# A change to a kernel

A Trainium2 kernel in Tile. Each change is traced through the code before it is run; then its result is given, and at the end why.

## The inputs

From the reference program:

~~~python
D_MODEL = 1024
BATCH = 1
SEQ = 1024
DEPTH = 1
HEAD_DIM = 64
NSA_HEADS = 8
NSA_KV_GROUPS = 2
NSA_WIDTH = NSA_HEADS * HEAD_DIM
CMP_STRIDE = 16
CMP_BLOCK = 2 * CMP_STRIDE
CMP_HIDDEN = 128
SLC_BLOCK = 64
SLC_TOPN = 16
NSA_WINDOW = 512
SLC_QUERY_BLOCK = 64
SWA_HEADS = 4
SWA_KV_HEADS = 2
SWA_WIDTH = SWA_HEADS * HEAD_DIM
SWA_WINDOW = 128
RWKV_HEADS = 4
RWKV_WIDTH = RWKV_HEADS * HEAD_DIM
DECAY_LORA = 64
ICLR_LORA = 64
VRES_LORA = 32
RWKV_SHIFT_WIDTH = 3 * RWKV_WIDTH + DECAY_LORA + ICLR_LORA
N_BRANCHES = 3
QUERY_BLOCK = 128
NORM_EPS = 1e-6
GN_EPS = 64e-5
NEG_INF = -1e30
FORCE = 1e9
F32 = jnp.float32
N_IN = sum(size for _, size in IN_SEGMENTS)
kernel_name = "hybrid_nsa_swa_rwkv7_gated_parallel"
_first_inputs = setup_inputs
_narrow_inputs = setup_inputs
~~~

The reference program's inputs, by name, type and shape:

~~~text
x: float32 [1, 1024, 1024]
norm_g: float32 [1, 1024]
w_in: float32 [1, 1024, 6808]
b_merge: float32 [1, 3, 1024]
cmp_pe_k: float32 [1, 32, 64]
cmp_w1_k: float32 [1, 2048, 128]
cmp_w2_k: float32 [1, 128, 64]
cmp_pe_v: float32 [1, 32, 64]
cmp_w1_v: float32 [1, 2048, 128]
cmp_w2_v: float32 [1, 128, 64]
swa_sinks: float32 [1, 4]
rwkv_mu: float32 [1, 896]
rwkv_w0: float32 [1, 256]
rwkv_w2: float32 [1, 64, 256]
rwkv_a0: float32 [1, 256]
rwkv_a2: float32 [1, 64, 256]
rwkv_k_k: float32 [1, 256]
rwkv_k_a: float32 [1, 256]
rwkv_r_k: float32 [1, 4, 64]
rwkv_ln_w: float32 [1, 256]
rwkv_ln_b: float32 [1, 256]
rwkv_v0: float32 [0, 256]
rwkv_v1: float32 [0, 256, 32]
rwkv_v2: float32 [0, 32, 256]
proj_a: float32 [1, 512, 1024]
proj_b: float32 [1, 256, 1024]
proj_c: float32 [1, 256, 1024]
w_out: float32 [1, 1024, 1024]
final_g: float32 [1024]
~~~

## The kernel

This version passes the check below. Parts that the changes do not touch are left out, as marked.

~~~python
import math
from contextlib import ExitStack
import concourse.bass as bass
import concourse.tile as tile
from concourse import mybir
from concourse._compat import with_exitstack
from concourse.masks import make_identity
F32 = mybir.dt.float32
F32R = mybir.dt.float32r
BF16 = mybir.dt.bfloat16
AF = mybir.ActivationFunctionType
OP = mybir.AluOpType
AX = mybir.AxisListType
PSUM = bass.MemoryType.PSUM
P = 128
T = 1024
D = 1024
KT = D // P
NH = 512
NB = T // P
CH = 64
NCH = T // CH
HB = CH // 2
G_LORA = (2400, 2400)
G_KK = (1000, 1500)
G_GM = (1390, 840)
G_BK = (600, 600)
G_UV = (190, 280)
G_INV = (15000, 16500)
G_P1 = (1680, 2800)
G_CH = (640, 1040)
G_GN = (2500, 3250)
G_V, G_CM = 13000, 2880
G_Q, G_SCORE, G_OWN, G_FIRST, G_LAST = (1510, 90, 1110), (500, 950, 950), 390, (780, 1390, 1330), (1000, 1140, 700)
TB, LATE = 6, 4
CP = 1
WR, WB = 512, 2
G_0, WP, PSP = 0, 1, 0
START = "x:0 wa:0-2 x:1 wa:2-8 k0:0-2 x:2 k0:2-8 x:3 z6 x:4 x:5 x:6 x:7"
SE = 0
RQ = 512
ORDER = (0, 1, 2, 3, 4, 5, 6, 7)
PB, NMB, LAG = 6, 4, 6
NEG = -1e30
LINE = 64
NORM_EPS = 1e-6
GN_EPS = 64e-5
DEC = math.exp(-0.5)
OFF = dict(a_q=0, kv_cmp=512, kv_slc=768, kv_win=1024, gate=1280, a_z=1304, b_q=1816,
           b_kv=2072, b_z=2328, c_shift=2584, c_z=3480, merge=3736)
W_TILES, W_COLS = {}, []
def _tile(name, *ranges):
    W_TILES[name] = len(W_COLS)
    W_COLS.append(ranges)
# ... lines 55 to 76 left out
V_COLS = [(OFF["kv_slc"] + 128, 64), (OFF["kv_win"] + 128, 64),
          (OFF["kv_slc"] + 192, 64), (OFF["kv_win"] + 192, 64),
          (OFF["b_kv"] + 128, 128), (OFF["gate"], 24)]
NV = sum(n for _, n in V_COLS)
VSET = {("slc", 0): 0, ("win", 0): 1, ("slc", 1): 2, ("win", 1): 3, ("b", 0): 4, ("b", 1): 5}
VEC = dict(norm_g=0, b_merge=8, mu_wa=32, mu_r=33, mu_k=35, mu_v=37, w0=39, a0=41, k_k=43,
           k_a=45, r_k=47, ln_w=49, ln_b=51)
NVEC = 53
class Stream:
    def __init__(self):
        self.tasks = []
        self.open = False
        self.due = 0.0
    def add(self, *gens):
        self.tasks += gens
    def run(self, ns):
        self.due += ns
        while self.due > 0 and self.tasks:
            self.open = True
            try:
                self.due -= next(self.tasks[0])
            except StopIteration:
                self.tasks.pop(0)
                self.open = False
    def first(self, *gens):
        i = int(self.open)
        self.tasks[i:i] = gens
    def need(self, *gens):
        while any(g in self.tasks for g in gens):
            dense(self.tasks.pop(0))
            self.open = False
    def finish(self):
        if self.open:
            dense(self.tasks.pop(0))
            self.open = False
    def drain(self):
        self.run(1e12)
def dense(gen):
    for _ in gen:
        pass
def lined(pool, cols, **kw):
    n = LINE // 4
    return pool.tile([P, (cols + n - 1) // n * n], F32, **kw)[:, 0:cols]
@with_exitstack
def trunk(ctx, tc, a, out):
    nc = tc.nc
    pe, act, dve, pool = nc.tensor, nc.scalar, nc.vector, nc.gpsimd
    cst = ctx.enter_context(tc.tile_pool(name="cst", bufs=1))
    edge = ctx.enter_context(tc.tile_pool(name="edge", bufs=1, side="right"))
    rowok = edge.tile([P, 8], F32, name="rowok")[:, 0:1]
    xh_stack = ctx.enter_context(ExitStack())
    xhp = xh_stack.enter_context(tc.tile_pool(name="xh", bufs=1, side="right"))
    wst = ctx.enter_context(tc.tile_pool(name="wst", bufs=2))
    pj_stack = ctx.enter_context(ExitStack())
    gst = pj_stack.enter_context(tc.tile_pool(name="gst", bufs=2))
    pj = pj_stack.enter_context(tc.tile_pool(name="pj", bufs=2, space=PSUM))
# ... lines 133 to 137 left out
    def col(name, i=0, t=vec):
        return t[:, VEC[name] + i:VEC[name] + i + 1]
    def split_w(src, n):
        hi, lo = wst.tile([P, n], F32R, name="wh"), wst.tile([P, n], F32R, name="wl")
        if not isinstance(src, list):
            src = [src[:, i:i + WR] for i in range(0, n, WR)]
        c1 = 0
        for piece in src:
            c = slice(c1, c1 + piece.shape[-1])
            c1 = c.stop
            load_w(wst.tile([P, WR], F32, name="wr", bufs=WB)[:, 0:piece.shape[-1]], piece, hi[:, c], lo[:, c])
        return hi, lo
    def load_w(raw, src, hi, lo):
        nc.sync.dma_start(raw, src)
        act.activation(hi, raw, AF.Copy)
        weng[0].tensor_sub(lo, raw, hi.bitcast(F32))
    weng = [dve]
    x_hi = xhp.tile([P, KT, T], F32R, name="x_hi")
    x_lo = xhp.tile([P, KT, T], F32R, name="x_lo")
    ident = cst.tile([P, P], F32, name="ident")
    make_identity(nc, ident)
    def mm3(ps, lhs, rhs, n):
        cost = max(107.0, ps.shape[-1] / 2.4)
        for k in range(n):
            lh, ll = lhs(k)
            rh, rl = rhs(k)
            pe.matmul(ps, lh, rh, start=k == 0, stop=False)
            yield cost
            pe.matmul(ps, lh, rl, start=False, stop=False)
            yield cost
            pe.matmul(ps, ll, rh, start=False, stop=k == n - 1)
            yield cost
    def weights(name):
        return [w.rearrange("p (k n) -> p k n", k=KT) for w in split_w(a["w"][W_TILES[name]], KT * P)]
    def product(hi, lo, ts, ps):
        return mm3(ps, lambda k: (hi[:, k], lo[:, k]), lambda k: (x_hi[:, k, ts], x_lo[:, k, ts]), KT)
    def project(name, evac, w=None):
        hi, lo = w or weights(name)
        for h in range(2):
            ts = slice(h * NH, (h + 1) * NH)
            ps = pj.tile([P, NH], F32, name="pj")
            yield from product(hi, lo, ts, ps)
            evac(h, ts, ps)
# ... lines 181 to 184 left out
    def zgate(i):
        def evac(h, ts, ps):
            t = gst.tile([P, NH], F32, name="gs")
            act.activation(t, ps, AF.Tanh, scale=0.5)
            dve.scalar_tensor_tensor(t, t, 1.0, ps, op0=OP.add, op1=OP.mult)
            nc.sync.dma_start(z_scr[i, :, ts], t)
        return f"z{i}", evac
    def mgate(br, m):
        def evac(h, ts, ps):
            t = gst.tile([P, NH], F32, name="gs")
            act.activation(t, ps, AF.Tanh, bias=col("b_merge", 8 * br + m, hvec), scale=0.5)
            nc.sync.dma_start(g_scr[br][m // 2][m % 2, :, ts], t)
        return f"m{br}{m}", evac
    fill = Stream()
# ... lines 199 to 201 left out
    dve.tensor_scalar(ovec, vec, -1.0, 1.0, op0=OP.mult, op1=OP.add)
    first = {}
    pj0_stack = ExitStack()
    pj0 = pj0_stack.enter_context(tc.tile_pool(name="pj0", bufs=1, space=PSUM))
    with tc.tile_pool(name="x0", bufs=1) as x0, tc.tile_pool(name="x0p", bufs=1, space=PSUM) as x0p:
        names, xrs = ("wa", "k0"), []
        ws = {n: [x0.tile([P, KT * P], F32R, name=f"w{i}{n}") for i in range(2)] for n in names}
        act.activation(lined(x0, 1, name="warm"), eps[:, 0:1], AF.Sqrt)
        for step in START.split():
            what, *c = step.split(":")
            if what == "x":
                xrs.append(x0.tile([P, D], F32, name="xr", bufs=6))
                nc.sync.dma_start(xrs[-1], a["x"][len(xrs) * P - P:len(xrs) * P])
            elif what in names:
                c0, c1 = [int(i) for i in c[0].split("-")]
                c = slice(c0 * P, c1 * P)
                load_w(x0.tile([P, (c1 - c0) * P], F32, name=f"raw{step}"), a["w"][W_TILES[what]][:, c], ws[what][0][:, c], ws[what][1][:, c])
            else:
                w6 = weights(what)
        for n in names:
            for h in range(2):
                first[n, h] = pj0.tile([P, NH], F32, name=f"p{n}{h}")
        def normalised(i):
            ts = slice(2 * i * P, 2 * i * P + 2 * P)
            for xr in xrs[2 * i:2 * i + 2]:
                ss = lined(x0, 2, name="ss", bufs=4)
                act.activation(x0.tile([P, D], F32, name="sq", bufs=2), xr, AF.Square, accum_out=ss[:, 0:1])
                act.activation(ss[:, 1:2], ss[:, 0:1], AF.Sqrt, bias=eps[:, 0:1], scale=1.0 / D)
                dve.reciprocal(ss[:, 1:2], ss[:, 1:2])
                dve.tensor_scalar(xr, xr, ss[:, 1:2], None, op0=OP.mult)
            for k2 in range(0, KT, 2):
                tr = x0p.tile([P, 2, 2, P], F32, name="tr", bufs=2)
                for j in range(2):
                    for b in range(2):
                        pe.transpose(tr[:, j, b], xrs[2 * i + b][:, (k2 + j) * P:(k2 + j + 1) * P], ident)
                for j in range(2):
                    k, t = k2 + j, tr[:, j].rearrange("p b t -> p (b t)")
                    act.activation(x_hi[:, k, ts], t, AF.Copy, scale=col("norm_g", k))
                    dve.scalar_tensor_tensor(x_lo[:, k, ts], t, col("norm_g", k), x_hi[:, k, ts].bitcast(F32),
                                             op0=OP.mult, op1=OP.subtract)
        def begun(i):
            h, o = divmod(i, 2)
            ts = slice(2 * i * P, 2 * i * P + 2 * P)
            for k in range(KT):
                for n in names:
                    ps = first[n, h][:, 2 * o * P:2 * o * P + 2 * P]
                    hi, lo = [w[:, k * P:(k + 1) * P] for w in ws[n]]
                    pe.matmul(ps, hi, x_hi[:, k, ts], start=k == 0, stop=False, skip_group_check=True)
                    pe.matmul(ps, lo, x_hi[:, k, ts], start=False, stop=False, skip_group_check=True)
                    pe.matmul(ps, hi, x_lo[:, k, ts], start=False, stop=k == KT - 1, skip_group_check=True)
        fill.add(project(*zgate(6), w6))
        normalised(0)
        for i in range(4):
            if i < 3:
                normalised(i + 1)
            begun(i)
            if i == 1:
                fill.run(5000)
    identb = cst.tile([P, P], BF16, name="identb")
    pool.tensor_copy(identb, ident)
    blk1 = cst.tile([P, P], F32R, name="blk1")
    with tc.tile_pool(name="blk", bufs=1) as bp:
        blk0 = bp.tile([P, P], F32, name="blk0")
        pool.memset(blk0, 0.0)
        pool.memset(blk0[0:64, 0:64], 1.0)
        pool.memset(blk0[64:128, 64:128], 1.0)
        pool.tensor_copy(blk1, blk0)
    caus = cst.tile([P, P], BF16, name="caus")
    pool.memset(caus, 0.0)
    pool.affine_select(caus, caus, pattern=[[-1, P]], compare_op=OP.is_ge, fill=NEG, base=0,
                       channel_multiplier=1)
    cmpm = cst.tile([P, NB, 64], BF16, name="cmpm")
    pool.memset(cmpm, 0.0)
    pool.affine_select(cmpm, cmpm, pattern=[[P, NB], [-16, 64]], compare_op=OP.is_ge, fill=NEG, base=-31,
                       channel_multiplier=1)
    seen = cst.tile([P, P], F32, name="seen")
    pool.memset(seen, 1.0)
    pool.affine_select(seen, seen, pattern=[[-1, P]], compare_op=OP.is_ge, fill=0.0, base=0, channel_multiplier=1)
    seen = seen.bitcast(mybir.dt.uint32)
    pool.memset(rowok, 1.0)
    pool.affine_select(rowok, rowok, pattern=[[0, 1]], compare_op=OP.is_ge, fill=0.0, base=-31,
                       channel_multiplier=1)
    fill.add(*[project(*zgate(i)) for i in (7, 4, 5, 0, 1, 2, 3)])
    fill.add(*[project(*mgate(b, m)) for b in (2, 0, 1) for m in range(8)])
    rwkv(tc, a, first, pj0_stack, ident, blk1, vec, hvec, ovec, eps, col, project, fill, y_scr, z_scr)
    weng[0] = (dve, pool)[WP]
    attention(tc, a, gst, ident, identb, caus, seen, cmpm, rowok, project, mm3, x_hi, x_lo, fill, o_scr)
    fill.drain()
    weng[0] = dve
# ... lines 291 to 293 left out
def rwkv(tc, a, first, pj0_stack, ident, blk1, vec, hvec, ovec, eps, col, project, fill, y_scr, z_scr):
    nc = tc.nc
    pe, act, dve, pool = nc.tensor, nc.scalar, nc.vector, nc.gpsimd
    with ExitStack() as st:
        big = st.enter_context(tc.tile_pool(name="rk", bufs=1))
        tmp = st.enter_context(tc.tile_pool(name="rkt", bufs=1))
        def t4(name):
            return tmp.tile([P, T], F32R if name in ("hi", "lo") else F32, name=name, tag="t4", bufs=9)
        def head_sums(ps, hi, lo):
            pe.matmul(ps, blk1, hi, start=True, stop=False)
            pe.matmul(ps, blk1, lo, start=False, stop=True)
        def lower(i, lo, x, hi):
            (dve, pool)[SE >> i & 1].tensor_sub(lo, x, hi.bitcast(F32))
        gmask = big.tile([P, 2, CH], F32, name="gmask")
# ... lines 308 to 312 left out
        keep = big.tile([P, NCH, CH], BF16, name="keep")
        pool.memset(keep, 1.0)
        pool.memset(keep[:, :, 0:1], 0.0)
        wa2 = big.tile([P, 256], F32, name="wa2")
        nc.scalar.dma_start(wa2, a["wa2"])
        def shifted(name, mu, out_tile):
            z = lined(tmp, T + 1, name="z")
            pool.memset(z[:, 0:1], 0.0)
            def evac(h, ts, ps):
                act.activation(z[:, 1 + h * NH:1 + (h + 1) * NH], ps, AF.Copy, scale=col(*mu))
                dve.scalar_tensor_tensor(out_tile[:, ts], ps, col(*mu, ovec), z[:, ts], op0=OP.mult, op1=OP.add)
            if (name, 0) in first:
                for h in range(2):
                    evac(h, slice(h * NH, (h + 1) * NH), first[name, h])
            else:
                fill.finish()
                dense(project(name, evac))
        wa = big.tile([P, T], F32, name="wa")
        shifted("wa", ("mu_wa", 0), wa)
        act.activation(wa[0:64], wa[0:64], AF.Tanh)
        xk0 = t4("xk")
        shifted("k0", ("mu_k", 0), xk0)
        pj0_stack.close()
        ps_g = st.enter_context(tc.tile_pool(name="rkg", bufs=4, space=PSUM))
        ps_c = st.enter_context(tc.tile_pool(name="rkc", bufs=1, space=PSUM))
        def keys(p, xk):
            kk, sq = t4("kk"), t4("sq")
            hl = t4("hi")
            for h in range(2):
                ts = slice(h * NH, (h + 1) * NH)
                dve.tensor_scalar(kk[:, ts], xk[:, ts], col("k_k", p), None, op0=OP.mult)
                act.activation(sq[:, ts], kk[:, ts], AF.Square)
                act.activation(hl[:, 0:NH], sq[:, ts], AF.Copy)
                lower(0, hl[:, NH:], sq[:, ts], hl[:, 0:NH])
                ps = ps_g.tile([P, NH], F32, name="g")
                head_sums(ps, hl[:, 0:NH], hl[:, NH:])
                act.activation(sq[:, ts], ps, AF.Sqrt)
                fill.run(G_KK[p])
            for i in range(0, T, RQ):
                ts = slice(i, i + RQ)
                dve.tensor_scalar(sq[:, ts], sq[:, ts], 1e-12, None, op0=OP.max)
                dve.reciprocal(sq[:, ts], sq[:, ts])
                dve.tensor_mul(kk[:, ts], kk[:, ts], sq[:, ts])
            return xk, kk
        fill.run(G_0)
        for p in range(2):
            if p == 0:
                xk, kk = keys(0, xk0)
            slw, ai = t4("lora"), t4("lora")
            psl = [[ps_g.tile([P, NH], F32, name="g") for h in range(2)] for j in range(2)]
            for h in range(2):
                for j in range(2):
                    rs = slice(64 * j, 64 * j + 64)
                    pe.matmul(psl[j][h], wa2[rs, p * P:(p + 1) * P], wa[rs, h * NH:(h + 1) * NH], start=True, stop=True)
            for j, (o, b) in enumerate(((slw, "w0"), (ai, "a0"))):
                for h in range(2):
                    act.activation(o[:, h * NH:(h + 1) * NH], psl[j][h], AF.Tanh, bias=col(b, p, hvec), scale=0.5)
            dve.tensor_scalar(slw, slw, 0.5 * DEC, 0.5 * DEC, op0=OP.mult, op1=OP.add)
            cl = t4("cl")
            dve.tensor_tensor_scan(cl, keep.rearrange("p c t -> p (c t)"), slw, 0.0, op0=OP.mult, op1=OP.add)
            dcum = t4("dcum")
            act.activation(dcum, cl, AF.Exp, scale=-1.0)
            act.activation(cl, cl, AF.Exp)
            dinv = cl
            fill.run(G_LORA[p])
            AR = big.tile([P, NCH, 2, CH], F32, name="AR")
            BK = big.tile([P, NCH, 2, CH], F32, name="BK")
            def c3(t):
                return t.rearrange("p (c t) -> p c t", t=CH)
            dve.tensor_mul(AR[:, :, 0, 1:], c3(kk)[:, :, 1:], c3(dcum)[:, :, 0:CH - 1])
            dve.tensor_copy(AR[:, :, 0, 0], c3(kk)[:, :, 0])
            dve.scalar_tensor_tensor(kk, ai, 1.0, kk, op0=OP.add, op1=OP.mult)
            dve.scalar_tensor_tensor(BK[:, :, 0], c3(kk), -0.5, c3(dinv), op0=OP.mult, op1=OP.mult)
            dve.tensor_scalar(ai, ai, -1.0, col("k_a", p, hvec), op0=OP.add, op1=OP.mult)
            dve.scalar_tensor_tensor(xk, ai, 1.0, xk, op0=OP.add, op1=OP.mult)
            dve.tensor_mul(BK[:, :, 1], c3(xk), c3(dinv))
            dchunk = big.tile([P, NCH], F32, name="dchunk")
            dve.tensor_copy(dchunk, c3(dcum)[:, :, CH - 1])
            xr = t4("xr")
            shifted(f"r{p}", ("mu_r", p), xr)
            dve.tensor_mul(AR[:, :, 1], c3(xr), c3(dcum))
            dve.scalar_tensor_tensor(xr, xr, col("r_k", p), xk, op0=OP.mult, op1=OP.mult)
            xrl, xrh = t4("lo"), t4("hi")
            act.activation(xrh, xr, AF.Copy)
            lower(1, xrl, xr, xrh)
            xv = tmp.tile([P, CH + T], F32, name="xv")
            pool.memset(xv[:, 0:CH], 0.0)
            shifted(f"v{p}", ("mu_v", p), xv[:, CH:])
            GM = big.tile([P, NCH, 2, 2, CH], F32, name="GM")
            for c0 in range(0, NCH, 4):
                psm = [ps_g.tile([P, 4, P], F32, name="g") for _ in range(2)]
                for c in range(4):
                    for h in range(2):
                        hs = slice(64 * h, 64 * h + 64)
                        pe.matmul(psm[h][:, c], BK[hs, c0 + c].rearrange("p j t -> p (j t)"),
                                  AR[hs, c0 + c].rearrange("p j t -> p (j t)"), start=True, stop=True)
                for h in range(2):
                    dve.tensor_tensor(GM[:, c0:c0 + 4, h].rearrange("p c j t -> p c (j t)"), psm[h],
                                      gmask.rearrange("p j t -> p (j t)").unsqueeze(1).to_broadcast([P, 4, P]),
                                      op=OP.mult)
                fill.run(G_GM[p])
            scr = tc.dram_tile([2, NCH, 2, HB, HB], F32, name=f"scr{p}")
            scr2 = tc.dram_tile([2, 2, NCH, 2, HB, HB], F32, name=f"scr2{p}")
            for b in range(2):
                nc.sync.dma_start(scr[b].rearrange("c h s t -> s (c h) t"),
                                  GM[b * HB:(b + 1) * HB, :, :, 0, b * HB:(b + 1) * HB].rearrange(
                                      "s c h t -> s (c h) t"))
            bonus = t4("bonus")
            for h in range(2):
                ts = slice(h * NH, (h + 1) * NH)
                ps = ps_g.tile([P, NH], F32, name="g")
                head_sums(ps, xrh[:, ts], xrl[:, ts])
                dve.tensor_mul(bonus[:, ts], ps, xv[:, CH + h * NH:CH + (h + 1) * NH])
            UV = big.tile([P, NCH, 2, 64], F32, name="UV")
            for c0 in range(0, NCH, 4):
                ps = ps_g.tile([P, 4, P], F32, name="g")
                for c in range(4):
                    pe.transpose(ps[:, c], xv[:, (c0 + c) * CH:(c0 + c) * CH + P], ident)
                act.activation(UV[64:128, c0:c0 + 4].rearrange("p c h v -> p c (h v)"), ps[64:128], AF.Copy)
                fill.run(G_UV[p])
            At = big.tile([CH, NCH, 2, 64], F32, name="At")
            for c8 in range(0, NCH, 8):
                ps = ps_g.tile([P, 8, 64], F32, name="g")
# ... lines 436 to 441 left out
                for c0 in range(c8, c8 + 8, 4):
                    ps = ps_g.tile([P, 4, P], F32, name="g")
                    for c in range(4):
                        pe.transpose(ps[0:CH, c], AR[:, c0 + c, 0], ident)
                    act.activation(At[:, c0:c0 + 4].rearrange("p c h k -> p c (h k)"), ps[0:CH], AF.Copy)
                fill.run(2 * G_UV[p])
            BKt = big.tile([P, NCH, P], F32, name="BKt")
            for c0 in range(0, NCH, 4):
                bs = t4("bs")[:, 0:8 * CH].rearrange("p (c t) -> p c t", c=4)
                dve.tensor_mul(bs, BK[:, c0:c0 + 4].rearrange("p c j t -> p c (j t)"),
                               dchunk[:, c0:c0 + 4].unsqueeze(2).to_broadcast([P, 4, 2 * CH]))
                fill.run(G_BK[p])
                ps = ps_g.tile([P, 4, P], F32, name="g")
                for c in range(4):
                    pe.transpose(ps[:, c], bs[:, c], ident)
                act.activation(BKt[:, c0:c0 + 4], ps, AF.Copy)
            IV = big.tile([P, NCH, 2, CH], F32, name="IV", tag="BK")
            IV = IV.rearrange("p c j t -> p (c j t)")
            AI = IV[0:64, 0:HB * HB].rearrange("p (s t) -> p s t", t=HB)
            TI = IV[0:64, HB * HB:].rearrange("p (s t) -> p s t", t=HB)
            nc.sync.dma_start(AI, scr.rearrange("b c h s t -> (b c h) s t"))
            dve.memset(TI, 0.0)
            dve.memset(IV[0:64, HB * HB::HB + 1], 1.0)
            pr = t4("pr")[0:64].rearrange("p (s t) -> p s t", t=HB)
            for j in range(HB - 1):
                n = HB - 1 - j
# ... lines 468 to 472 left out
            nc.sync.dma_start(scr2[1].rearrange("b c h s t -> (b c h) s t"), pr)
            T1 = t4("T1")[0:HB].rearrange("p (m t) -> p m t", t=HB)
            nc.sync.dma_start(T1, scr2[0, 0].rearrange("c h s t -> s (c h) t"))
            TT = big.tile([CH, 2 * NCH, CH], F32, name="TT")
            pool.memset(TT[HB:CH, :, 0:HB], 0.0)
            for b in range(2):
                nc.sync.dma_start(TT[b * HB:(b + 1) * HB, :, b * HB:(b + 1) * HB],
                                  scr2[1, b].rearrange("c h s t -> s (c h) t"))
            fill.run(G_INV[p])
            P1 = t4("P1")[0:CH, 0:NCH * HB].rearrange("p (m t) -> p m t", t=HB)
            for q in range(2):
                ps = ps_g.tile([P, NCH, HB], F32, name="g")
# ... lines 485 to 488 left out
                ps = ps_g.tile([P, NCH, HB], F32, name="g")
# ... lines 490 to 492 left out
                act.activation(TT[0:HB, q * NCH:(q + 1) * NCH, HB:CH], ps[0:HB], AF.Copy)
                fill.run(G_P1[p])
            TA = big.tile([CH, NCH, 2, 64], F32, name="TA", tag="BK")
            TAT = t4("TAT").rearrange("p (c t) -> p c t", t=CH)
            TB = [t4("TB").rearrange("p (c h t) -> p c h t", c=8, t=CH) for _ in range(2)]
# ... lines 498 to 500 left out
            S = t4("S").rearrange("p (c v) -> p c v", v=64)
            pss = []
            for c8 in range(0, NCH, 8):
                psN = ps_c.tile([P, 8, 64], F32, name="psN", bufs=2)
                pss.append(psN)
                psT = ps_g.tile([P, 8, CH], F32, name="g")
# ... lines 507 to 510 left out
                for c0 in range(c8, c8 + 8, 4):
                    psA = ps_g.tile([P, 4, 2, 64], F32, name="g")
                    psU = ps_g.tile([P, 4, 2, 64], F32, name="g")
# ... lines 514 to 519 left out
                    act.activation(UV[0:64, c0:c0 + 4], psU[CH:P], AF.Copy)
                    fill.run(G_BK[p])
                psB = ps_g.tile([P, 8, 64], F32, name="g")
                for c in range(c8, c8 + 8):
# ... lines 524 to 528 left out
                for c in range(c8, c8 + 8):
                    for h in range(2):
                        hs = slice(64 * h, 64 * h + 64)
                        pe.matmul(psN[hs, c - c8], BKt[:, c, hs], UV[:, c, h], start=c == c8, stop=False,
                                  skip_group_check=True)
                fill.run(G_BK[p])
            pool.memset(S[:, 0], 0.0)
            Sb = big.tile([P, NCH, 2, 64], F32, name="Sb", tag="At")
            pool.memset(Sb[0:64, :, 1], 0.0)
            pool.memset(Sb[64:128, :, 0], 0.0)
            for c in range(NCH - 1):
                ps = pss[c // 8][:, c % 8]
                if c > 0:
                    pe.matmul(ps, TB[c // 8][:, c % 8].rearrange("p h t -> p (h t)"), S[:, c], start=False, stop=True,
                              skip_group_check=True)
                dve.scalar_tensor_tensor(S[:, c + 1], S[:, c], dchunk[:, c:c + 1], ps, op0=OP.mult, op1=OP.add)
                fill.run(G_CH[p])
            y = t4("y")
            z = t4("oz")
            nc.sync.dma_start(z, z_scr[6 + p])
            for c8 in range(0, NCH, 8):
                for h in range(2):
                    hs = slice(64 * h, 64 * h + 64)
                    act.activation(Sb[hs, c8:c8 + 8, h], S[hs, c8:c8 + 8], AF.Copy)
                ps = ps_g.tile([P, 4, P], F32, name="g")
                for c in range(8):
                    hs = slice(64 * (c % 2), 64 * (c % 2) + 64)
                    pe.matmul(ps[hs, c // 2], TAT[:, c8 + c], Sb[:, c8 + c].rearrange("p h v -> p (h v)"),
                              start=c < 2, stop=True, skip_group_check=True)
                for j in range(2):
                    u = UV[0:64, c8 + j:c8 + 8:2].rearrange("p c h v -> p c (h v)")
                    dve.tensor_add(u, u, ps[64 * j:64 * j + 64])
                fill.run(G_CH[p])
                psy = ps_g.tile([P, 8, CH], F32, name="g")
                for c in range(c8, c8 + 8):
                    for h in range(2):
                        hs = slice(64 * h, 64 * h + 64)
                        pe.matmul(psy[hs, c - c8], UV[:, c, h], GM[:, c, h, 1], start=True, stop=False)
                        pe.matmul(psy[hs, c - c8], Sb[:, c, h], AR[:, c, 1], start=False, stop=True)
                act.activation(y[:, c8 * CH:(c8 + 8) * CH], psy.rearrange("p c t -> p (c t)"), AF.Copy)
                fill.run(G_CH[p])
            if p == 0:
                xk = t4("xk")
                shifted("k1", ("mu_k", 1), xk)
                later = keys(1, xk)
            for h in range(2):
                ts = slice(h * NH, (h + 1) * NH)
                ps = ps_g.tile([P, NH], F32, name="g")
                ys = t4("hi")
                act.activation(ys[:, NH:], y[:, ts], AF.Copy)
                lower(2, ys[:, 0:NH], y[:, ts], ys[:, NH:])
                head_sums(ps, ys[:, NH:], ys[:, 0:NH])
                dve.scalar_tensor_tensor(y[:, ts], ps, -1.0 / 64, y[:, ts], op0=OP.mult, op1=OP.add)
                ys, sq2 = t4("hi"), t4("sq")[:, 0:NH]
                act.activation(sq2, y[:, ts], AF.Square)
                act.activation(ys[:, NH:], sq2, AF.Copy)
                lower(3, ys[:, 0:NH], sq2, ys[:, NH:])
                fill.run(G_GN[p])
                ps = ps_g.tile([P, NH], F32, name="g")
                head_sums(ps, ys[:, NH:], ys[:, 0:NH])
                act.activation(sq2, ps, AF.Sqrt, bias=eps[:, 1:2], scale=1.0 / 64)
                for i in range(0, NH, min(NH, RQ)):
                    dve.reciprocal(sq2[:, i:i + RQ], sq2[:, i:i + RQ])
                dve.scalar_tensor_tensor(y[:, ts], y[:, ts], col("ln_w", p), sq2, op0=OP.mult, op1=OP.mult)
                dve.scalar_tensor_tensor(y[:, ts], y[:, ts], col("ln_b", p), bonus[:, ts], op0=OP.add, op1=OP.add)
                pool.tensor_mul(y[:, ts], y[:, ts], z[:, ts])
            nc.sync.dma_start(y_scr[p], y)
            if p == 0:
                xk, kk = later
def attention(tc, a, gst, ident, identb, caus, seen, cmpm, rowok, project, mm3, x_hi, x_lo, fill, o_scr):
    nc = tc.nc
    pe, act, dve, pool = nc.tensor, nc.scalar, nc.vector, nc.gpsimd
    with ExitStack() as st:
        qk = st.enter_context(tc.tile_pool(name="qk", bufs=1))
        kv = st.enter_context(tc.tile_pool(name="kv", bufs=1))
        def queries(name):
            q = [qk.tile([P, T], F32R, name="q", bufs=4) for _ in range(2)]
            def evac(h, ts, ps):
                for i in range(2):
                    own, oth = slice(64 * i, 64 * i + 64), slice(64 - 64 * i, 128 - 64 * i)
                    act.activation(q[i][own, ts], ps[own], AF.Copy, scale=0.125)
                    dve.scalar_tensor_tensor(q[i][oth, ts], ps[own], 0.125, q[i][own, ts].bitcast(F32), op0=OP.mult,
                                             op1=OP.subtract)
            return q, project(name, evac)
        def keys(name):
            k = [[qk.tile([P, T], F32R, name="k", bufs=4) for _ in range(2)] for _ in range(2)]
            def evac(h, ts, ps):
                for i in range(2):
                    own, oth = slice(64 * i, 64 * i + 64), slice(64 - 64 * i, 128 - 64 * i)
                    act.activation(k[i][0][own, ts], ps[own], AF.Copy)
                    for o in (own, oth):
                        dve.tensor_sub(k[i][1][o, ts], ps[own], k[i][0][own, ts].bitcast(F32))
                    act.activation(k[i][0][oth, ts], k[i][0][own, ts].bitcast(F32), AF.Copy)
            return k, project(name, evac)
        def qkeys(kname, *qnames):
            k, *gens = keys(kname)
            q = []
            for n in qnames:
                t, gen = queries(n)
                q += t
                gens.append(gen)
            fill.first(*gens)
            return k, q, gens
        V = kv.tile([P, NB, 6, 2, 64], F32R, name="V")
        gate = kv.tile([P, NB, 24], F32, name="gate")
        with tc.tile_pool(name="wv", bufs=1, side="right") as wvp, \
                tc.tile_pool(name="pjv", bufs=2, space=PSUM) as pjv:
            raw = wvp.tile([P, KT, NV], F32, name="raw")
            hi, lo = [wvp.tile([P, KT, (NV + 15) // 16 * 16], F32R, name=n)[:, :, 0:NV] for n in ("hi", "lo")]
# ... lines 638 to 642 left out
            kb, qb, gens = qkeys("kb", "qb0", "qb1")
            fill.run(G_V)
            for b in range(NB):
                bs = slice(b * P, (b + 1) * P)
                ps = pjv.tile([P, NH], F32, name="pjv")
# ... lines 648 to 653 left out
        ps_s = st.enter_context(tc.tile_pool(name="ps_s", bufs=3, space=PSUM))
        ps_o = st.enter_context(tc.tile_pool(name="ps_o", bufs=1, space=PSUM))
        kcc = kv.tile([P, 2, 2, 64], F32R, name="kcc")
        vcc = kv.tile([P, 2, 2, 64], F32R, name="vcc")
        with tc.tile_pool(name="cm", bufs=1, side="right") as cm:
            x2s = []
            for name, i in (("kc", 0), ("vc", 1)):
                x2 = cm.tile([P, 2, T + 32], F32, name="x2", bufs=2)
# ... lines 662 to 664 left out
                pec = cm.tile([P, 16], F32, name="pec", bufs=2)
                nc.sync.dma_start(pec, a["pe"][i])
                dve.tensor_copy(x2[:, 0, T:T + 32:2], pec)
                def evac(h, ts, ps):
                    for g in range(2):
                        hs = slice(64 * g, 64 * g + 64)
                        dve.tensor_copy(x2[0:64, g, ts], ps[hs])
                        u = slice(max(1, h * NH), (h + 1) * NH)
                        act.activation(x2[64:128, g, u.start - 1:u.stop - 1], x2[0:64, g, u], AF.Copy)
                fill.finish()
                dense(project(name, evac))
            fill.run(G_CM)
            for i in range(2):
                w1 = cm.tile([P, 16, P], F32, name="w1", bufs=2)
                nc.sync.dma_start(w1, a["w1"][i])
                w2 = cm.tile([P, 64], F32, name="w2", bufs=2)
                nc.sync.dma_start(w2, a["w2"][i])
                ph = ps_o.tile([P, 2, 65], F32, name="tr", bufs=2)
# ... lines 683 to 687 left out
                th = cm.tile([P, 2, 64], F32, name="cth")
                act.activation(th, ph[:, :, 0:64], AF.Tanh, bias=bias[:, 1:2], scale=0.5)
                hb = cm.tile([P, 2, 64], F32, name="hb")
                dve.tensor_scalar(hb, ph[:, :, 0:64], bias[:, 0:1], None, op0=OP.add)
                dve.scalar_tensor_tensor(hb, th, 1.0, hb, op0=OP.add, op1=OP.mult)
                fill.run(G_CM)
                po = ps_o.tile([P, 2, 64], F32, name="pv")
                if i == 0:
                    w2d = cm.tile([P, 2, 64], F32, name="w2d")
# ... lines 697 to 702 left out
                else:
                    hd = cm.tile([P, 2, 2, 64], F32, name="hd")
# ... lines 705 to 712 left out
        wk = st.enter_context(tc.tile_pool(name="wk", bufs=2))
        def mask(ps, m):
            pe.matmul(ps, identb, m, start=False, stop=True, skip_group_check=True)
        def emit(pv, i, qs):
            o = wk.tile([64, 4, P], F32, name="o")
            act.activation(o, pv[64:128], AF.Copy)
            dve.tensor_add(o, pv[0:64], o)
            nc.sync.dma_start(o_scr[i, :, :, qs].rearrange("h d q -> d h q"), o)
        late = []
        def flush(n):
            while len(late) > n:
                late.pop(0)()
        def products(pv, v, th, tl, start=False, stop=False):
            pe.matmul(pv, v.rearrange("p j d -> p (j d)"), th, start=start, stop=False, skip_group_check=True)
            pe.matmul(pv, v.rearrange("p j d -> p (j d)"), tl, start=False, stop=stop, skip_group_check=True)
        def transposes(p4, both, prods):
            tr = ps_o.tile([P, 4, P], F32, name="tr", bufs=2)
            for h in range(4):
                pe.transpose(tr[:, h], p4[h], ident)
            th = wk.tile([P, 4, P], F32R, name="th", bufs=TB)
            act.activation(th, tr, AF.Copy)
            tl = wk.tile([P, 4, P], F32R, name="tl", bufs=TB)
# ... lines 735 to 739 left out
            for t, name in ((th, "th"), (tl, "tl")):
                f = wk.tile([P, 4, P], F32R, name=name, bufs=TB)
# ... lines 742 to 749 left out
        def swa_unit(b, kb, qb):
            un = Unit()
            qs = slice(b * P, (b + 1) * P)
            nk = 1 if b == 0 else 2
            k0 = max(0, b - 1) * P
            nm = wk.tile([P, 4, 4], F32, name="nm", bufs=NMB)
            p4 = wk.tile([P, 4, P], F32, name="p", bufs=PB)
            def score(u):
                us = slice(2 * u, 2 * u + 2)
                ps = ps_s.tile([P, 2, nk, P], F32, name="s")
# ... lines 760 to 764 left out
                if b == 0:
                    mask(ps[:, :, 0], caus.unsqueeze(1).to_broadcast([P, 2, P]))
                else:
                    dve.copy_predicated(ps[:, :, 0], seen.unsqueeze(1).to_broadcast([P, 2, P]), ps[:, :, 1])
                dve.tensor_reduce(nm[:, 0, us], ps[:, :, 0], axis=AX.X, op=OP.max, negate=True)
# ... lines 770 to 781 left out
            def block():
                def prods(*parts):
                    pv = ps_o.tile([P, 4, P], F32, name="pv")
                    for j in range(nk):
                        th, tl = parts[2 * j:2 * j + 2]
                        for g in range(2):
                            gs = slice(2 * g, 2 * g + 2)
                            products(pv[:, gs], V[:, b - j, 4 + g], th[:, gs], tl[:, gs], start=j == 0 and g == 0,
                                     stop=j == nk - 1)
                    emit(pv, 2, qs)
                transposes([p4[:, h] for h in range(4)], nk == 2, prods)
# ... lines 793 to 795 left out
        def cmp_unit(g, b, q, pv):
            un = Unit()
            qs = slice(b * P, (b + 1) * P)
            nm = wk.tile([P, 4, 4], F32, name="nm", bufs=NMB)
            p4 = wk.tile([P, 4, 64], F32, name="p", bufs=PB)
            def score():
                ps = ps_s.tile([P, 4, 2, 64], F32, name="s")
# ... lines 803 to 815 left out
            def block():
                tr = ps_o.tile([P, 2, P], F32, name="tr", bufs=2)
                for i in range(2):
                    pe.transpose(tr[:, i], p4[:, 2 * i:2 * i + 2].rearrange("p j n -> p (j n)"), ident)
                t = wk.tile([P, 2, 2, P], F32R, name="th", bufs=TB)
# ... lines 821 to 824 left out
                def prods():
                    pe.matmul(pv[0], vcc[:, g].rearrange("p j d -> p (j d)"), t.rearrange("p i j q -> p (i j) q"),
                              start=False, stop=True, skip_group_check=True)
                    emit(pv[0], g, qs)
# ... lines 829 to 832 left out
        def nsa_unit(g, b, br, ks, q, pv):
            un = Unit()
            qs = slice(b * P, (b + 1) * P)
            wrap = br == 2 and b >= 4
            k0 = b - 4 if wrap else 0
            nb = 4 if wrap else b + 1
            w = nb * P
            nchunk = (w + NH - 1) // NH
            nm = wk.tile([P, 2, 4, 4], F32, name="nm", bufs=NMB)
            ps_of = {}
            own = []
            def weights(h, c):
                t, i = ps_of[h, c]
                return t[:, i]
            def score_own():
                ps = ps_s.tile([P, 4, P], F32, name="s")
                for h in range(4):
                    for j in range(2):
                        pe.matmul(ps[:, h], q[h][:, qs], ks[j][:, qs], start=h == 0 and j == 0, stop=h == 3 and j == 1,
                                  skip_group_check=True)
                own.append(wk.tile([P, 4, P], F32, name="p", bufs=PB))
                act.activation(own[0], ps, AF.Copy)
            def score(c, h0, nh):
                n = min(NH, w - c * NH)
                hs = slice(h0, h0 + nh)
                if h0 % 2 == 0:
                    p = wk.tile([P, max(nh, 2), n], F32, name="p", bufs=PB)
                    for i in range(max(nh, 2)):
                        ps_of[h0 + i, c] = p, i
                ps = ps_s.tile([P, nh, n], F32, name="s")
# ... lines 863 to 878 left out
            def scale():
                gt = gate[:, b, 8 * br + 4 * g:8 * br + 4 * g + 4]
                if nchunk == 2:
# ... lines 882 to 890 left out
                    dve.tensor_mul(nm[:, :, 3], nm[:, :, 2], m.unsqueeze(1).to_broadcast([P, 2, 4]))
                else:
                    dve.reciprocal(nm[:, 0, 3], nm[:, 0, 1])
                    dve.tensor_mul(nm[:, 0, 3], nm[:, 0, 3], gt)
                for c in range(nchunk):
                    for h in range(4):
                        p = weights(h, c)
                        eng = pool if PSP and c == nchunk - 1 and h >= PSP else dve
                        eng.tensor_scalar(p, p, nm[:, c, 3, h:h + 1], None, op0=OP.mult)
            def block(kb_):
                both = wrap and kb_ == 0
                def prods(th, tl, *far):
                    if br == 1 and kb_ == 0:
                        pv.append(ps_o.tile([P, 4, P], F32, name="pv"))
                    s = VSET["slc" if br == 1 else "win", g]
                    products(pv[0], V[:, b if both else k0 + kb_, s], th, tl, start=br == 1 and kb_ == 0)
                    if both:
                        products(pv[0], V[:, k0, s], *far)
                c, o = divmod(kb_ * P, NH)
                transposes([weights(h, c)[:, o:o + P] for h in range(4)], both, prods)
# ... lines 911 to 919 left out
        def pipeline(units, part):
            todo, ahead, n = [], 0.0, 0
            for un in units:
                for size, step in un.s:
# ... lines 924 to 929 left out
                    n += 1
                    fill.run((G_SCORE[part] * size or G_OWN) + (G_FIRST[part] if n <= 4 else 0))
                todo += un.t
            nxt = qkeys(f"ka{part}", f"qa{2 * part}", f"qa{2 * part + 1}") if part < 2 else None
            while todo:
                todo.pop(0)()
                flush(LATE)
                fill.run(G_LAST[part])
            flush(0)
            return nxt
# ... lines 940 to 942 left out
        fill.need(*gens)
        fill.run(G_Q[0])
        ahead = pipeline([swa_unit(b, kb, qb) for b in range(NB)], 0)
        for g in range(2):
            (ks, kw), q, gens = ahead
            fill.need(*gens)
            fill.run(G_Q[1 + g])
            units = []
            for b in ORDER:
# ... lines 952 to 954 left out
def finish(tc, a, out, eps, split_w, mm3, wst, y_scr, o_scr, z_scr, g_scr):
    nc = tc.nc
    pe, act, dve, pool = nc.tensor, nc.scalar, nc.vector, nc.gpsimd
    KB = ((0, 4), (4, 2), (6, 2))
    GF, GL = (6, 7), {(2, 0): (4,), (2, 2): (5,), (2, 4): (0,), (2, 6): (1,), (1, 0): (2,), (1, 2): (3,)}
    HB_, GB, YB, TT_, OB = 5, 4, 14, 3, 1
    WO = {(1, 2): (4,), (1, 6): (5,), (0, 0): (6, 7), (0, 2): (0, 1), (0, 4): (2, 3)}
    with ExitStack() as st:
        wo = st.enter_context(tc.tile_pool(name="wo", bufs=1, side="right"))
        mxp = st.enter_context(tc.tile_pool(name="mx", bufs=1, side="right"))
        mixed = mxp.tile([P, KT, T], F32, name="mixed")
        fgp = st.enter_context(tc.tile_pool(name="fgp", bufs=1))
        fg = fgp.tile([P, D], F32, name="fg")
        po = st.enter_context(tc.tile_pool(name="op", bufs=4, space=PSUM))
        hp = st.enter_context(tc.tile_pool(name="hp", bufs=2))
        wk = yp = st.enter_context(tc.tile_pool(name="yy", bufs=YB))
        def parts(names, shape, first):
            return [(hp if first else yp).tile(shape, F32R, name=n, tag="ya" if first else "yy") for n in names]
        with tc.tile_pool(name="pp", bufs=4, space=PSUM) as pp:
            def gated(i):
                y_hi, y_lo = parts(("y_hi", "y_lo"), [P, T], i == GF[0])
                y = hp.tile([P, T], F32, name="y", tag="h", bufs=HB_)
# ... lines 977 to 979 left out
                else:
                    z = hp.tile([P, T], F32, name="z", tag="h", bufs=HB_)
# ... lines 982 to 993 left out
            for br in (2, 1, 0):
                i0, n = KB[br]
                for m2 in range(0, 8, 2):
# ... lines 997 to 999 left out
                    gs = [wk.tile([P, 2, NH], F32, name="g", tag="g", bufs=GB) for _ in range(2)]
# ... lines 1001 to 1004 left out
                    for k in WO.get((br, m2), ()):
                        if k < 4:
                            o_hi[k], o_lo[k] = parts(("o_hi", "o_lo"), [P, D], k == 0)
                        else:
                            o_hi[k], o_lo[k] = [wo.tile([P, D], F32R, name=n, tag=f"wo{k}", bufs=2) for n in ("o_hi", "o_lo")]
                        raw = hp.tile([P, D], F32, name="wor", tag="wor", bufs=OB)
                        nc.sync.dma_start(raw, a["w_out"][k])
                        for h in range(2):
                            ns = slice(h * NH, (h + 1) * NH)
                            act.activation(o_hi[k][:, ns], raw[:, ns], AF.Copy)
                            dve.tensor_sub(o_lo[k][:, ns], raw[:, ns], o_hi[k][:, ns].bitcast(F32))
                    last = br == 0 and m2 == 6
                    for m, h in (0, 0), (1, 0), (0, 1), (1, 1):
                        ts = slice(h * NH, (h + 1) * NH)
                        ps = pp.tile([P, NH], F32, name="pp")
                        dense(mm3(ps, lambda k: (hi[:, m, k], lo[:, m, k]),
                                  lambda k: [y[:, ts] for y in ys[i0 + k]], n))
                        mx = mixed[:, m2 + m, ts]
                        if br == 2:
                            dve.scalar_tensor_tensor(mx, gs[h][:, m], 1.0, ps, op0=OP.add, op1=OP.mult)
                        else:
                            t = wk.tile([P, NH], F32, name="t", tag="t", bufs=TT_)
                            dve.scalar_tensor_tensor(t, gs[h][:, m], 1.0, ps, op0=OP.add, op1=OP.mult)
                            eng = dve if last else pool
                            eng.tensor_add(mx, mx, t)
        nc.sync.dma_start(fg, a["final_g"].to_broadcast([P, D]))
        for b in range(NB):
            bs = slice(b * P, (b + 1) * P)
            x = hp.tile([P, D], F32, name="x", tag="h", bufs=HB_)
            nc.sync.dma_start(x, a["x"][bs])
            sq = wk.tile([P, D], F32, name="sq", tag="g", bufs=GB)
            ss = wk.tile([P, 4], F32, name="ss", bufs=2)
            mh, ml = [yp.tile([P, KT, P], F32R, name=n, tag="yy") for n in ("mh", "ml")]
            for ks in (slice(0, 6), slice(6, 8)):
                act.activation(mh[:, ks], mixed[:, ks, bs], AF.Copy, scale=0.5)
                dve.scalar_tensor_tensor(ml[:, ks], mixed[:, ks, bs], 0.5, mh[:, ks].bitcast(F32), op0=OP.mult,
                                         op1=OP.subtract)
            cuts = (0, 512, 768, 1024) if b == NB - 1 else (0, 512, 1024)
            for i, (n0, n1) in enumerate(zip(cuts, cuts[1:])):
                ns = slice(n0, n1)
                ps = po.tile([P, NH], F32, name="op")[:, 0:n1 - n0]
                dense(mm3(ps, lambda k: (mh[:, k], ml[:, k]), lambda k: (o_hi[k][:, ns], o_lo[k][:, ns]), KT))
                dve.tensor_add(x[:, ns], x[:, ns], ps)
                act.activation(sq[:, ns], x[:, ns], AF.Square, accum_out=ss[:, i:i + 1])
                if i:
                    dve.tensor_add(ss[:, 0:1], ss[:, 0:1], ss[:, i:i + 1])
                pool.tensor_mul(x[:, ns], x[:, ns], fg[:, ns])
            act.activation(ss[:, 0:1], ss[:, 0:1], AF.Sqrt, bias=eps[:, 0:1], scale=1.0 / D)
            dve.reciprocal(ss[:, 0:1], ss[:, 0:1])
            act.activation(x[:, 0:NH], x[:, 0:NH], AF.Copy, scale=ss[:, 0:1])
            dve.tensor_scalar(x[:, NH:], x[:, NH:], ss[:, 0:1], None, op0=OP.mult)
            nc.scalar.dma_start(out[bs, 0:NH], x[:, 0:NH])
            nc.sync.dma_start(out[bs, NH:], x[:, NH:])
def _layout(i):
    import numpy as np
    w = i["w_in"][0]
    tiles = np.stack([np.concatenate([w[:, c:c + n] for c, n in r], axis=1) for r in W_COLS])
    o = {}
    o["w"] = tiles.reshape(len(W_COLS), KT, P, P).transpose(0, 2, 1, 3).reshape(len(W_COLS), P, KT * P)
    wv = np.concatenate([w[:, c:c + n] for c, n in V_COLS], axis=1)
    o["wv"] = wv.reshape(KT, P, NV).transpose(1, 0, 2)
    x = i["x"][0]
    o["x"] = x
    o["xT"] = x.T.reshape(KT, P, T).transpose(1, 0, 2)
    mu = i["rwkv_mu"][0]
    vecs = [i["norm_g"][0], i["b_merge"][0].reshape(-1), mu[768:], mu[:768]]
    vecs += [i["rwkv_" + n][0].reshape(-1) for n in ("w0", "a0", "k_k", "k_a", "r_k", "ln_w", "ln_b")]
    o["vec"] = np.concatenate([v.reshape(-1, P) for v in vecs]).T
    o["wa2"] = np.concatenate([i["rwkv_w2"][0], i["rwkv_a2"][0]])
# ... lines 1074 to 1083 left out
def kernel(**inputs):
    import numpy as np
    import concourse.bacc as bacc
    from concourse.bass_utils import run_bass_kernel_spmd as run
    arrays = _layout({k: np.asarray(v) for k, v in inputs.items()})
    nc = bacc.Bacc("TRN2", target_bir_lowering=False, num_devices=1)
    aps = {k: nc.dram_tensor(k, v.shape, mybir.dt.from_np(v.dtype), kind="ExternalInput").ap()
           for k, v in arrays.items()}
    out = nc.dram_tensor("out", (T, D), F32, kind="ExternalOutput").ap()
    with tile.TileContext(nc) as tc:
        trunk(tc, aps, out)
    r = run(nc, [arrays], core_ids=[0])
    return r.results[0]["out"].reshape(1, T, D)
~~~

## The check

Each version is built for the chip and then run in the instruction-level simulator with its race detector on. The run must end, and the outputs must be finite and agree with the reference within bounds. A version can fail by a data race, a semaphore race, a deadlock, NaN or inf, wrong values, a read of memory that it has not written, or a refusal by the build. The simulator fills memory that was never written with NaN and refuses most reads of bytes that still belong to an earlier tile. Tile gives a tile its slot at its first write; tiles of one tag take their slots in the order in which the code first writes them, while other ready work may be reordered; a deadlock over slots is found when the kernel is built. The race detector takes semaphore waits and drains, with what follows from them, as order. Queue order serves between TensorE's matmuls and transposes, except in the row-tile case below; on another engine it does not order a compute instruction's write after an earlier compute instruction's read, whatever the distance. It also counts as data races, when nothing orders them, two engines on one PSUM bank and 32-partition quadrant, reads included; two matmuls from different row tiles of one tiling mode into one bank and quadrant; and two Pool instructions in which different Q7 cores both read or both write the same 16 partitions, the cores being counted from each operand's start partition. A wait on an engine's compute instruction covers its earlier compute instructions. Most reads of SBUF or PSUM bytes last written under another tensor's name are refused, padding included.

## Change 1, to the kernel above

~~~diff
--- before.py
+++ after.py
@@ -239,12 +239,12 @@
                     act.activation(x_hi[:, k, ts], t, AF.Copy, scale=col("norm_g", k))
                     dve.scalar_tensor_tensor(x_lo[:, k, ts], t, col("norm_g", k), x_hi[:, k, ts].bitcast(F32),
                                              op0=OP.mult, op1=OP.subtract)
-        def begun(i):
+        def begun(i, n2=1):
             h, o = divmod(i, 2)
-            ts = slice(2 * i * P, 2 * i * P + 2 * P)
+            ts = slice(2 * i * P, 2 * (i + n2) * P)
             for k in range(KT):
                 for n in names:
-                    ps = first[n, h][:, 2 * o * P:2 * o * P + 2 * P]
+                    ps = first[n, h][:, 2 * o * P:2 * (o + n2) * P]
                     hi, lo = [w[:, k * P:(k + 1) * P] for w in ws[n]]
                     pe.matmul(ps, hi, x_hi[:, k, ts], start=k == 0, stop=False, skip_group_check=True)
                     pe.matmul(ps, lo, x_hi[:, k, ts], start=False, stop=False, skip_group_check=True)
@@ -254,9 +254,11 @@
         for i in range(4):
             if i < 3:
                 normalised(i + 1)
-            begun(i)
+            if i < 2:
+                begun(i)
             if i == 1:
-                fill.run(5000)
+                fill.run(5500)
+        begun(2, 2)
     identb = cst.tile([P, P], BF16, name="identb")
     pool.tensor_copy(identb, ident)
     blk1 = cst.tile([P, P], F32R, name="blk1")
@@ -367,6 +369,9 @@
             for j, (o, b) in enumerate(((slw, "w0"), (ai, "a0"))):
                 for h in range(2):
                     act.activation(o[:, h * NH:(h + 1) * NH], psl[j][h], AF.Tanh, bias=col(b, p, hvec), scale=0.5)
+            fill.run(G_LORA[p])
+            xr = t4("xr")
+            shifted(f"r{p}", ("mu_r", p), xr)
             dve.tensor_scalar(slw, slw, 0.5 * DEC, 0.5 * DEC, op0=OP.mult, op1=OP.add)
             cl = t4("cl")
             dve.tensor_tensor_scan(cl, keep.rearrange("p c t -> p (c t)"), slw, 0.0, op0=OP.mult, op1=OP.add)
@@ -374,7 +379,6 @@
             act.activation(dcum, cl, AF.Exp, scale=-1.0)
             act.activation(cl, cl, AF.Exp)
             dinv = cl
-            fill.run(G_LORA[p])
             AR = big.tile([P, NCH, 2, CH], F32, name="AR")
             BK = big.tile([P, NCH, 2, CH], F32, name="BK")
             def c3(t):
@@ -388,8 +392,6 @@
             dve.tensor_mul(BK[:, :, 1], c3(xk), c3(dinv))
             dchunk = big.tile([P, NCH], F32, name="dchunk")
             dve.tensor_copy(dchunk, c3(dcum)[:, :, CH - 1])
-            xr = t4("xr")
-            shifted(f"r{p}", ("mu_r", p), xr)
             dve.tensor_mul(AR[:, :, 1], c3(xr), c3(dcum))
             dve.scalar_tensor_tensor(xr, xr, col("r_k", p), xk, op0=OP.mult, op1=OP.mult)
             xrl, xrh = t4("lo"), t4("hi")
@@ -1039,7 +1041,7 @@
                 act.activation(mh[:, ks], mixed[:, ks, bs], AF.Copy, scale=0.5)
                 dve.scalar_tensor_tensor(ml[:, ks], mixed[:, ks, bs], 0.5, mh[:, ks].bitcast(F32), op0=OP.mult,
                                          op1=OP.subtract)
-            cuts = (0, 512, 768, 1024) if b == NB - 1 else (0, 512, 1024)
+            cuts = (0, 512, 896, 1024) if b == NB - 1 else (0, 512, 1024)
             for i, (n0, n1) in enumerate(zip(cuts, cuts[1:])):
                 ns = slice(n0, n1)
                 ps = po.tile([P, NH], F32, name="op")[:, 0:n1 - n0]
~~~

### Trace

1. The diff, hunk by hunk.
 - `begun(i, n2=1)`: widens the column slices `ts` (of `x_hi`, `x_lo`) and `ps` (of the `pj0` banks `first[n, h]`) by a factor `n2`.
 - Loop tail: `begun(i)` only for i < 2, `fill.run(5000)` becomes `fill.run(5500)`, and `begun(2, 2)` follows the loop. It touches the stream, the `pj` PSUM tiles, `gst`, `x_hi` and `x_lo`.
 - rwkv: `fill.run(G_LORA[p])`, `xr = t4("xr")` and `shifted(f"r{p}", ...)` move up to just after the Tanh pair. They touch tag `t4` (9 slots), `z`, `wst` and `pj`.
 - Two removals at the old places of those lines.
 - finish: the last block's cuts become (0, 512, 896, 1024). They touch `op` tiles, the `o_hi`/`o_lo` slices and `ss` columns 0 to 2.

2. `begun` indices. For i=0, `divmod(0, 2)` = (0, 0), ts = 0:256, ps = `first[n, 0][:, 0:256]`. For i=1, (0, 1), ts = 256:512, ps columns 256:512. For `begun(2, 2)`, (1, 0), ts = 512:1024, ps = `first[n, 1][:, 0:512]`. All four 256-column groups are covered. The output of 512 fp32 columns is exactly one 2 KiB bank, the limit that the Trainium skill's PSUM page gives for a matmul.

3. Accumulation flags. Is any partial sum cleared? `start=k == 0` on `first[n, 1]` is now issued once per bank, before anything else is in it. On `first[n, 0]`, the start of i=1 comes after the group of i=0 has ended, and cleared bits leave data alone. Each `first[n, h]` is a bank of its own. No sum is lost.

4. Operands of `begun(2, 2)`. It reads columns 512:1024 of `x_hi` and `x_lo` for every k. `normalised(2)` writes 512:768 (emitted at trip i=1) and `normalised(3)` writes 768:1024 (emitted at trip i=2). Both are in code before the call after the loop, and the call stands inside the `with` that holds `ws`. Those reads are covered.

5. The stream budget. The only queued task at that point is `project(*zgate(6), w6)`, added just before `normalised(0)`. `due` starts at 0.0, and no printed line runs the stream earlier. Lines 199 to 201 are left out, but they precede that `fill.add`. Each `next` yields `cost = max(107.0, ps.shape[-1] / 2.4)`, with `ps` of 512 columns: 213.33.
 - Half h=0 is KT * 3 = 24 matmuls, hence 24 yields.
 - With 5000: after 23 yields due = 5000 - 4906.7 = 93.3, so the 24th runs and due = -120. The generator stops on the last matmul of h=0.
 - With 5500: after 24 yields due = 5500 - 5120 = 380, still above 0, so `run` calls `next` a 25th time.

6. What does the 25th `next` emit? `mm3` ends, `evac(0, ts, ps)` of `zgate` runs (a Tanh, a VectorE multiply and a DMA to `z_scr`), then h becomes 1 with `ts = slice(h * NH, (h + 1) * NH)` = 512:1024. A second `pj` tile is taken. `pe.matmul(ps, lh, rh, start=k == 0, stop=False)` is issued with rh = `x_hi[:, 0, 512:1024]`. due = 166.7, so a 26th `next` issues `pe.matmul(ps, lh, rl, ...)` with rl = `x_lo[:, 0, 512:1024]`. due = -46.7, and the run stops.

7. Who has written those bytes by then? Trip i=1 is `normalised(2)`, `begun(1)`, `fill.run(5500)`. So far `normalised(0)`, (1) and (2) have been emitted, with ts = 0:256, 256:512 and 512:768. Columns 768:1024 of `x_hi[:, 0]` and `x_lo[:, 0]` are written only by `normalised(3)`, which is emitted at trip i=2, after these two matmuls. Could the scheduler put the writes first? Dependencies follow the order in which the code traces accesses, so the later write of 768:1024 is a write after the read, and must wait for the matmul. The reads therefore precede the writes on every schedule.

8. What do the bytes hold? `x_hi` and `x_lo` come from `xhp`, opened near the start of `trunk` with bufs=1. The only printed writers are the activation and `scalar_tensor_tensor` in `normalised`. Columns 768:1024 were not written under that name, so the read meets unwritten memory, which the simulator holds as NaN. That would also spoil columns 256:512 of the second half's z6 sum, which goes through Tanh into `z_scr[6]`. Correct data written later does not undo the accumulated value.

9. The moved `xr`. First writes in tag `t4` for p=0 now run xk, kk, sq, hi, slw, ai, xr, cl, dcum: nine tiles for nine slots. sq and the `hi` of `keys` are finished before, so `xrh` and `xrl` find released slots. For p=1 the live set is xk, kk, slw, ai, xr, cl, dcum, while the first pass's tiles end with instructions already emitted. No slot waits on a later instruction.

10. The moved `shifted`. `fill.finish()` ends an open projection before r{p} is projected, so the `wst` and `pj` tiles of that projection have no pending readers in later code. `z` has one slot, whose last reader is the evac of the k projection, emitted earlier. `psl` is read by the Tanh pair before the moved `fill.run`. The decay arithmetic touches neither `xr` nor `z`. No fault here.

11. The cuts. Pieces 512:896 and 896:1024 have 384 and 128 columns, each under one bank, and fill `ss` columns 0 to 2 of 4. Columns 512 to 1023 are still covered once, so the sum of squares is complete.

12. Weighing. The rwkv and finish changes and the wider `begun` close. The extra 500 in `fill.run` carries the stream past its 24th matmul into h=1 before `normalised(3)` exists, a certain read of unwritten columns on every schedule. NaN in the product is its consequence, and the read itself is met first. The forecast is a failure by reading memory never written.

Verdict before the run: it reads memory that it has not written, or goes out of bounds (chance of passing: 4 in 100).

### Result

The version read memory that it had not written, or went out of bounds.

~~~text
RuntimeError: Attempt to read data for sbuf tensor x_hi_79 (id: 9) accessed memory that's partially uninitialized
~~~

## Trying a fix

Steps 5 to 8 found this fault. The message's x_hi is the tile that the 25th yield's matmul reads at columns 512:1024, while 768:1024 still await normalised(3). The line at fault is fill.run(5500); a repair can keep the stream within 24 yields at trip i=1, or run the rest after the loop.

~~~diff
--- before.py
+++ after.py
@@ -258,5 +258,5 @@
                 begun(i)
             if i == 1:
-                fill.run(5500)
+                fill.run(5000)
         begun(2, 2)
     identb = cst.tile([P, P], BF16, name="identb")
~~~

With 5000 the stream stops at due = -120 after its 24th matmul, all in columns 0:512, which normalised(0) and normalised(1) wrote. The wider begun(2, 2), the earlier xr and the new cuts stay. The risk is a fault that the first one hid; the slot order of tag t4 after the move of xr, where nine slots hold nine live names for p=0, is not one, since a deadlock over slots is found when the kernel is built and the first run got past that. The recount of those slots finds each release in earlier code, so a pass is likely. Chance of passing: 88 in 100.

The patched version passed the check.

The pass confirms that the 500 extra was the whole fault; the patched version was not run on a chip. The patch cures it and gives up only the raised budget. The extra could instead run after `normalised(3)`, from trip i=2 on. The other hunks passed together, not alone. The forecast's "nine slots hold nine live names" is false: `sq`, the `hi` of `keys` and `slw` are finished when `dcum` is first written, which leaves six.

## Why change 1 failed

Tile's dependencies follow the order in which the code emits accesses, so a read emitted before its write stays before it; the run agrees with this. Before the change, `fill.run(5000)` protected these lines by ending inside the first half. A chip would be harmed (not run): the matmul would add products of stale SBUF bytes to the z6 sum, so `z_scr[6]` would be wrong.

The trace in hindsight. Steps 5 to 8 decided it, and their arithmetic holds on a recount. The message prints neither the instruction nor the columns, but the patched version changes only the budget and passes, which ties the fault to it. The patched version keeps the 512-column `begun(2, 2)`, the moved `xr` and `shifted(f"r{p}", ...)`, and the 896 cut, so its pass supports steps 2 to 4 and 9 to 11 taken together. The live set of seven that step 9 gives for p=1 is one too large: the scan is the last reader of `slw`, and `dcum` is first written after it, so at most six of those tiles are live at once. Step 5 noted that left-out lines precede `fill.add` and rested on no printed line running the stream earlier; the pass does not contradict that.

To carry over. When a change raises the budget of a generator-driven filler, count its yields to the last one and check that every slice it then reaches has been written by code emitted earlier, since later writes are ordered after the read.
